# A change to a kernel

A Trainium2 kernel in raw Bass. Each change is traced through the code before it is run; then its result is given, and at the end why.

## The inputs

From the reference program:

~~~python
D_MODEL = 1024
BATCH = 1
SEQ = 512
DEPTH = 1
HEAD_DIM = 64
Q_BLOCK = 128
NSA_HEADS = 8
NSA_KV = 2
NSA_BLOCK = 64
NSA_TOPN = 16
NSA_LOCAL = 2
NSA_WINDOW = 512
NSA_CMP_HIDDEN = 256
SWA_HEADS = 8
SWA_KV = 2
SWA_WINDOW = 128
DIFF_HEADS = 4
N_EXPERTS = 64
TOP_K = 8
N_GROUPS = 8
TOPK_GROUPS = 4
EXPERT_DIM = 256
SHARED_DIM = 256
ROUTED_SCALE = 2.5
MOE_BLOCK = 128
PLE_DIM = 256
ALPHA = (2 * DEPTH) ** 0.25
BETA = (8 * DEPTH) ** -0.25
LN_EPS = 1e-5
NEG = -1e30
FORCE = 1e4
IN_SIZES = (NSA_HEADS * HEAD_DIM,) + (NSA_KV * HEAD_DIM,) * 6 + (NSA_HEADS * 3,) + \
    (SWA_HEADS * HEAD_DIM, SWA_KV * HEAD_DIM, SWA_KV * HEAD_DIM) + \
    (DIFF_HEADS * 2 * HEAD_DIM,) * 3 + (3 * D_MODEL,)
IN_COLS = sum(IN_SIZES)
kernel_name = "hybrid_nsa_swa_diff_moe_deepnorm"
~~~

The reference program's inputs, by name, type and shape:

~~~text
x: float32 [1, 512, 1024]
p: float32 [1, 1, 512, 256]
w_in: float32 [1, 1024, 6680]
nsa_pe_k: float32 [1, 64, 64]
nsa_w1_k: float32 [1, 4096, 256]
nsa_w2_k: float32 [1, 256, 64]
nsa_pe_v: float32 [1, 64, 64]
nsa_w1_v: float32 [1, 4096, 256]
nsa_w2_v: float32 [1, 256, 64]
swa_sinks: float32 [1, 8]
diff_lq1: float32 [1, 64]
diff_lk1: float32 [1, 64]
diff_lq2: float32 [1, 64]
diff_lk2: float32 [1, 64]
diff_norm_g: float32 [1, 128]
w_branch_a: float32 [1, 512, 1024]
w_branch_b: float32 [1, 512, 1024]
w_branch_c: float32 [1, 512, 1024]
w_out: float32 [1, 1024, 1024]
ln1_g: float32 [1, 1024]
ln1_b: float32 [1, 1024]
router_w: float32 [1, 1024, 64]
router_bias: float32 [1, 64]
exp_w_gate: float32 [1, 64, 1024, 256]
exp_w_up: float32 [1, 64, 1024, 256]
exp_w_down: float32 [1, 64, 256, 1024]
sh_w_gate: float32 [1, 1024, 256]
sh_w_up: float32 [1, 1024, 256]
sh_w_down: float32 [1, 256, 1024]
ple_w_proj: float32 [1, 256, 1024]
ple_w_gate: float32 [1, 1024, 1024]
ln2_g: float32 [1, 1024]
ln2_b: float32 [1, 1024]
~~~

## The kernel

This version passes the check below. Parts that the changes do not touch are left out, as marked.

~~~python
import math
import numpy as np
import concourse.bass as bass
from concourse import mybir
from contextlib import ExitStack
F32 = mybir.dt.float32
F32R = mybir.dt.float32r
BF16 = mybir.dt.bfloat16
I32 = mybir.dt.int32
U32 = mybir.dt.uint32
ALU = mybir.AluOpType
ACT = mybir.ActivationFunctionType
AXX = mybir.AxisListType.X
P = 128
T, D = 512, 1024
NT, ND = T // P, D // P
# ... lines 17 to 20 left out
F = 256
NF = F // P
# ... lines 23 to 59 left out
def build(nc, A, out):
    ctx = ExitStack()
    with ctx:
        def sem(name):
            return ctx.enter_context(nc.semaphore(name))
# ... lines 65 to 81 left out
        def at(off, n):
            return place(off, n, F32)
# ... lines 84 to 104 left out
        S = at(40960, 4096).rearrange("p (u n) -> p u n", n=T)
# ... lines 106 to 110 left out
        distc = at(51968, NT * NBLK).rearrange("p (i n) -> p i n", i=NT)
        x0 = at(32768, 4096).rearrange("p (i d) -> p i d", i=NT)
        odn = at(19200, 2048).rearrange("p (i c) -> p i c", i=NT)
        oc = at(8960, 2048).rearrange("p (j t) -> p j t", t=T)
        merged = at(11008, 4096).rearrange("p (m t) -> p m t", t=T)
# ... lines 116 to 122 stand in the diff
        ppw = at(45056, 2048).rearrange("p (k d) -> p k d", k=2)
        pn = at(47104, 1024).rearrange("p (i c) -> p i c", i=NT)
        pT = at(49152, 1024).rearrange("p (k t) -> p k t", k=2)
        rw = at(22272, 512).rearrange("p (k e) -> p k e", k=ND)
        NR = 4
        gu_at, gu_upper_at, down_at = [12288, 16384, 0, 4096], [20480, 24576], [10240, 8192]
        def gu_raw(r):
            return at(gu_at[r], 2 * ND * F)
        def gu_lower(r):
            return half_at(gu_at[r], 2 * ND * F)
        def gu_upper(r):
            return half_at(gu_upper_at[r % 2], 2 * ND * F)
        def gate_up(v):
            return v.rearrange("p (w k f) -> p w k f", w=2, k=ND)
        def down_w(r):
            return at(down_at[r % 2], NF * D).rearrange("p (k d) -> p k d", k=NF)
        xg = at(40960, 4096).rearrange("p (r d) -> p r d", r=NR)
        xgh = half_at(49152, 2048).rearrange("p (r k s) -> p r k s", r=2, k=ND)
        xgl = half_at(36864, 2048).rearrange("p (r k s) -> p r k s", r=2, k=ND)
# ... lines 142 to 147 left out
        ple_sg = at(43008, 1024).rearrange("p (r t) -> p r t", r=2)
        RW5 = at(47104, 640).bitcast(BF16).rearrange("p (e i c) -> p e i c", e=NEXP, c=5)
        posE = at(47744, 256).rearrange("p (e i) -> p e i", i=NT)
        hT = at(51200, 512).rearrange("p (r k s) -> p r k s", r=2, k=NF)
        dest = at(51712, 32).bitcast(U32).rearrange("p (i k) -> p i k", i=NT)
        def last_rows(n):
            return at(n * D, D) if n < NT * TOPK - 4 else at(40960 + (n - NT * TOPK + 4) * D, D)
# ... lines 155 to 171 left out
        before = [at(11968, 64), at(12032, 64)]
# ... lines 173 to 207 left out
        bank = [ctx.enter_context(nc.psum_tensor(f"bank{n}", [P, 512], F32)) for n in range(8)]
        x1_dram = nc.dram_tensor("x1_rows", (T, D), F32, kind="Internal").ap()
        gates_dram = nc.dram_tensor("gate_rows", (2 * D, T), F32, kind="Internal").ap()
        y_dram = nc.dram_tensor("y_rows", (YROWS, D), F32, kind="Internal").ap()
# ... lines 212 to 222 left out
        chain = sem("vector_chain")
# ... lines 224 to 232 left out
            "turned", "turned_out", "pv_done", "o_out"))
        sq_done, rms_in, rms_root, od_ready, oct_done, oct_out = (sem(n) for n in (
            "sq_done", "rms_in", "rms_root", "od_ready", "oct_done", "oct_out"))
        big_in = [sem(f"big_in{s}") for s in range(2)]
# ... lines 237 to 242 stand in the diff
        x1t_done, x1t_out, x1_stored = sem("x1t_done"), sem("x1t_out"), sem("x1_stored")
        pt_done, pt_out = sem("pt_done"), sem("pt_out")
        route_done, route_sig, sel_ready, pos_done, pos_used = (sem(n) for n in (
            "route_done", "route_sig", "sel_ready", "pos_done", "pos_used"))
        ple_done, ple_sig, ple_used = sem("ple_done"), sem("ple_sig"), sem("ple_used")
        sh_gu, sh_sig, sh_h, sh_ht, sh_hto, sh_y, sh_used = (sem(n) for n in (
            "sh_gu", "sh_sig", "sh_h", "sh_ht", "sh_hto", "sh_y", "sh_used"))
        index_chain = sem("index_chain")
        cnt_ready, hot_ready, hot_used, idx_done, idx_used = (sem(n) for n in (
            "cnt_ready", "hot_ready", "hot_used", "idx_done", "idx_used"))
# ... lines 253 to 256 left out
        e_upper, e_lower, xgl_out = sem("e_upper"), sem("e_lower"), sem("xgl_out")
# ... lines 258 to 266 left out
        row_added, out_ready, stored = sem("row_added"), sem("out_ready"), sem("stored")
        experts_done = sem("experts_done")
        w_rows = A["w_in"][0].rearrange("(k p) c -> p k c", p=P)
        w1k = A["nsa_w1_k"][0].rearrange("(a p) f -> p a f", p=P)
        w1v = A["nsa_w1_v"][0].rearrange("(a p) f -> p a f", p=P)
        def slot_of(n):
            return n % NSLOT
        def chunk(n, width=256):
            o = slot_of(n) * SLOT
            return W[:, o:o + ND * width].rearrange("p (k c) -> p k c", k=ND)
        def upper(n, width=256):
            o = upper_at[n % 2]
            return half_at(o, ND * width).rearrange("p (k c) -> p k c", k=ND)
        def lower(n, width=256):
            return half_at(slot_of(n) * SLOT, ND * width).rearrange("p (k c) -> p k c", k=ND)
# ... lines 282 to 284 left out
        def w1_chunk(w, c):
            return at(w1_at[NW1 * w + c], 2048).rearrange("p (a f) -> p a f", a=ND)
        def query_groups(n, dst):
            return [("Q", n + j // 2, (j % 2) * P, (dst, j), SCALE, j % 2) for j in range(4)]
# ... lines 289 to 295 left out
        for base, dst, scale in ((3, qc, SCALE), (5, kd, 1.0)):
            REST += [("T", REST0 + base + j // 2, (j % 2) * P, dst[:, j, :], scale, j % 2)
# ... lines 298 to 302 left out
        SPILL = 2 * ND
        REST += [("T", REST0 + NGATE0 + q // 2, (q % 2) * P,
                  gates_ring[:, q % 2, :] if q < SPILL else gates_kept[:, q - SPILL, :], 1.0, q % 2)
                 for q in range(3 * ND)]
        NCHUNK = len(IN_CHUNKS)
        def gates(n):
            return gates_kept[:, n, :] if n < ND else gates_back[:, n - ND, :]
        NXG = 2 * NT
        G0, G1 = NXG, NXG + len(FIRST)
        FREED = {desc[1]: G0 + n + 1 for n, desc in enumerate(FIRST + REST)}
# ... lines 313 to 340 left out
            return dist[:, T - n:T]
        big0 = W[:, 0:4096]
        big1 = W[:, BIG:BIG + 4096]
        bigs = [big0, big1]
# ... lines 345 to 353 stand in the diff
        def second(b, it, r):
            return NEXP // 2 * b + 2 * it + r // 2
        def turn(b, it, r):
            return NEXP * b + NR * it + r
        block = ctx.enter_context(nc.Block())
        @block.sync
        def _(sp):
# ... lines 361 to 369 left out
            for i in range(NT):
                sp.dma_start(x0[:, i, :], A["x"][0, i * P:(i + 1) * P, :]).then_inc(x_in[i], 16)
            for n in range(1, NSLOT):
                load_chunk(n)
            for w, src in enumerate((w1k, w1v)):
                for c in range(NW1):
                    sp.dma_start(w1_chunk(w, c), src[:, ND * c:ND * c + ND, :]).then_inc(w1_in[w], 16)
                load_chunk(NSLOT + w)
# ... lines 378 to 384 stand in the diff
                else:
                    sp.wait_ge(*BIG_FREED[n - 2])
                for dst, src in parts:
                    sp.dma_start(dst, src).then_inc(big_in[n % 2], 16)
            for b, name in enumerate(("w_branch_a", "w_branch_b", "w_branch_c")):
                src = A[name][0]
                if b < 2:
                    src = src.rearrange("(two j d) n -> two d j n", two=2, j=4)
                    parts = [(wb[b][DH * s:DH * s + DH], src[s]) for s in range(2)]
                else:
                    parts = [(wb[b], src.rearrange("(j p) n -> p j n", p=P))]
                big_load(B_BR + b, parts)
                if b == 1:
# ... lines 398 to 402 left out
                    sp.wait_ge(o_out, OUT0[NJ])
                    sp.dma_start(xr, A["x"][0].rearrange("(i p) d -> p i d", p=P)).then_inc(xr_in, 16)
                    sp.dma_start(ppw, A["ple_w_proj"][0].rearrange("(k p) d -> p k d", p=P)).then_inc(ppw_in, 16)
            wo = A["w_out"][0].rearrange("(k p) d -> p k d", p=P)
# ... lines 407 to 414 stand in the diff
            sp.dma_start(rbias, A["router_bias"][0:1, :].to_broadcast([P, NEXP])).then_inc(late_in, 16)
# ... lines 416 to 424 stand in the diff
                if not (isinstance(n, int) and n < NR):
                    sp.wait_ge(gu_done, n - NR + 1)
                for w, name in enumerate(("exp_w_gate", "exp_w_up")):
                    sp.dma_start(gate_up(gu_raw(r))[:, w], A[name][0, bass.ds(e, 1)].rearrange(
                        "e (p k) f -> p (e k) f", p=P)).then_inc(wgu_in[r], 16)
            def load_down(b, it, r):
                n = turn(b, it, r)
                e = NR * it + r
                if not (isinstance(n, int) and n < 2):
                    sp.wait_ge(y_done, n - 1)
                sp.dma_start(down_w(r), A["exp_w_down"][0, bass.ds(e, 1)].rearrange(
                    "e (p k) d -> p (e k) d", p=P)).then_inc(wd_in[r % 2], 16)
# ... lines 437 to 449 stand in the diff
                        load_gate_up(b, 0, r)
                for r in range(NR):
                    if b or r >= 2:
                        load_down(b, 0, r)
# ... lines 454 to 462 left out
            sp.wait_ge(cnt_ready, 1)
# ... lines 464 to 476 left out
            for i in range(NT):
                sp.wait_ge(out_ready, i + 1)
                sp.dma_start(out[0, i * P:(i + 1) * P, :], acc[:, i, :]).then_inc(stored, 16)
            sp.wait_ge(stored, 16 * NT)
        @block.gpsimd
        def _(pool):
# ... lines 483 to 515 left out
            for i in range(NT):
                pool.wait_ge(x1_ready, i + 1)
                pool.dma_start(x1_dram[i * P:(i + 1) * P, :], x1[:, i, :]).then_inc(x1_stored, 16)
# ... lines 519 to 523 left out
            pool.wait_ge(ple_used, 2 * NT)
# ... lines 525 to 529 left out
            def gather(b, it, r):
                n = turn(b, it, r)
# ... lines 532 to 539 left out
            def scatter(b, it, r):
                n = turn(b, it, r)
# ... lines 542 to 560 left out
            pool.wait_ge(cnt_ready, 1)
# ... lines 562 to 584 left out
        def _(act):
            act.dma_start(pe_raw[0:32, 0, :], A["nsa_pe_k"][0].rearrange("(l two) d -> l (two d)", two=2)).then_inc(const_in, 16)
            act.dma_start(pe_raw[0:32, 1, :], A["nsa_pe_v"][0].rearrange("(l two) d -> l (two d)", two=2)).then_inc(const_in, 16)
            act.dma_start(w2[:, 0:128].rearrange("p (f d) -> p f d", f=2),
                          A["nsa_w2_k"][0].rearrange("(f p) d -> p f d", p=P)).then_inc(const_in, 16)
            act.dma_start(w2[:, 128:256].rearrange("p (f d) -> p f d", f=2),
                          A["nsa_w2_v"][0].rearrange("(f p) d -> p f d", p=P)).then_inc(const_in, 16)
            act.dma_start(sinks, A["swa_sinks"][0:1, :].to_broadcast([P, 8])).then_inc(const_in, 16)
            for n, name in enumerate(("diff_lq1", "diff_lk1", "diff_lq2", "diff_lk2")):
                act.dma_start(lq[:, n, :], A[name][0:1, :].to_broadcast([P, DH])).then_inc(const_in, 16)
            with nc.allow_non_contiguous_dma(reason="a column of 128 gains"):
                act.dma_start(gcol, A["diff_norm_g"][0].rearrange("(p o) -> p o", o=1)).then_inc(const_in, 16)
# ... lines 597 to 610 left out
            def group_evac(n, group):
                form, _, _, dst, scale, _ = group
                src = group_bank(n)
# ... lines 614 to 617 left out
                if isinstance(dst, str):
                    w = 0 if dst == "kc" else 1
                    for kv in range(2):
                        for par in range(2):
                            last = act.activation(
                                KV[DH * par:DH * par + DH, w, :, 8 * kv:8 * kv + 8],
                                src[DH * kv:DH * kv + DH, :].rearrange(
                                    "p (n l two) -> p two l n", n=NBLK, two=2)[:, par], ACT.Copy)
                    last.then_inc(group_out, 1)
                elif form == "Q":
                    q_dst, m = dst
                    for half in range(2):
                        g, j = divmod(2 * m + half, 4)
                        last = act.activation(q_dst[DH * g:DH * g + DH, j, :], src[DH * half:DH * half + DH, :],
                                              ACT.Copy, scale=scale)
                    last.then_inc(group_out, 1)
                elif form == "V":
                    i = group[2]
                    act.activation(vs[:, i, :], src[:, 0:P], ACT.Copy)
                    act.activation(vw[:, i, :], src[:, P:2 * P], ACT.Copy)
                    act.activation(ga[:, i, :], src[:, 2 * P:2 * P + 24], ACT.Sigmoid).then_inc(group_out, 1)
                elif form == "N":
                    act.activation(dst, src[:, :].rearrange("p (i c) -> p i c", i=NT), ACT.Copy).then_inc(group_out, 1)
                elif form == "N2":
                    act.activation(dst, src[:, :].rearrange("p (i c) -> p i c", i=2), ACT.Copy).then_inc(group_out, 1)
                else:
                    act.activation(dst, src[:, :], ACT.Copy, scale=scale).then_inc(group_out, 1)
# ... lines 645 to 679 left out
            def turned_evacs(s, part):
# ... lines 681 to 686 left out
                if CLOSES[s] and part:
# ... lines 688 to 692 left out
                    else:
                        dst = ob if kind == "swa" else oa
                        act.activation(dst[rows, :, i * P:(i + 1) * P],
# ... lines 696 to 718 left out
            for n in range(24):
# ... lines 720 to 724 left out
                if n >= ND and n % 4 == 0:
                    act.wait_ge(gates_in[n // 4 - 2], 16)
                act.activation(gates(n), gates(n), ACT.Sigmoid).then_inc(sig_done, 1)
# ... lines 728 to 733 left out
            def residual(i):
                act.wait_ge(x1_ready, i + 1)
                act.activation(acc[:, i, :], x1[:, i, :], ACT.Copy, scale=ALPHA).then_inc(residual_in, 1)
# ... lines 737 to 742 left out
            for k in range(2):
                act.wait_ge(pt_done, k + 1)
                act.activation(pT[:, k, :], bank[4 + k][:, :], ACT.Copy).then_inc(pt_out, 1)
            x1t_evac(NT - 1)
# ... lines 747 to 757 stand in the diff
                if isinstance(n, int) and n < 2:
                    if n == 1:
                        act.wait_ge(sh_gu, NT)
# ... lines 761 to 771 stand in the diff
                for half in range(2):
                    act.wait_ge(xgt_done, 2 * n + half + 1)
                    if half == 0 and not (isinstance(n, int) and n < 2):
                        act.wait_ge(gu_done, n - 1)
                    act.activation(xgh[:, r % 2, 4 * half:4 * half + 4, :],
                                   bank[half][:, :].rearrange("p (k s) -> p k s", k=4), ACT.Copy).then_inc(xgt_out, 1)
            def gate_sig(b, it, r):
                n = turn(b, it, r)
# ... lines 780 to 782 left out
                act.activation(sg[:, r % 2, :], bank[2 + r % 2][:, 0:F], ACT.Sigmoid).then_inc(e_sig, 1)
            def y_evac(b, it, r):
                n = turn(b, it, r)
# ... lines 786 to 790 left out
            def expert_acts(b):
                if b:
                    weights_upper(b, 0, 0)
                    weights_upper(b, 0, 1)
                xgt_evac(b, 0, 0)
                def step(it, r, before, after=2):
# ... lines 797 to 799 left out
                    if after >= 2:
                        weights_upper(b, it + (r + 2) // NR, (r + 2) % NR)
# ... lines 802 to 813 left out
            act.wait_ge(cnt_ready, 1)
# ... lines 815 to 831 left out
        def _(dve):
            links = [0]
            in_loop = [False]
            def link(ins):
                links[0] += 1
                ins.then_inc(chain, 1)
                dve.wait_ge(chain, links[0])
            dve.memset(vcmp, 0.0)
            dve.memset(esum[:, :, :].rearrange("p r j -> p (r j)"), 0.0)
            def split_lower(n):
                dve.wait_ge(upper_ready, n + 1)
                w = width_of(n)
                dve.tensor_tensor(lower(n, w), chunk(n, w), upper(n, w), ALU.subtract).then_inc(lower_ready, 1)
            split_lower(0)
            for n in range(2 * NT):
# ... lines 847 to 849 left out
                dve.tensor_tensor(xl[cut], group_bank(n)[:, :].rearrange("p (k t) -> p k t", k=4), xh[cut],
                                  ALU.subtract).then_inc(x_low, 1)
            dve.wait_ge(const_in, 16 * 10)
            link(dve.tensor_tensor(lq[:, 0:3:2, :], lq[:, 0:3:2, :], lq[:, 1:4:2, :], ALU.mult))
            dve.tensor_reduce(lamt[:, 0:2], lq[:, 0:3:2, :], axis=AXX, op=ALU.add).then_inc(lam_dot, 1)
            dve.wait_ge(lam_exp, 1)
            link(dve.tensor_tensor(lamt[:, 0:1], lamt[:, 3:4], lamt[:, 2:3], ALU.subtract))
            dve.memset(lamv, 1.0)
            link(dve.tensor_scalar(gcol, gcol, 1.0 - LAMBDA_INIT, None, ALU.mult))
            for j in (1, 3):
                last = dve.tensor_scalar(lamv[:, j:j + 1], lamt[:, 0:1], -LAMBDA_INIT, None, ALU.add)
# ... lines 861 to 864 left out
            for w in range(2):
                dve.wait_ge(group_out, G0 + 4 + w + 1)
                dve.tensor_tensor(KV[:, w], KV[:, w], pe2[:, w, :].unsqueeze(2).to_broadcast([P, 32, 16]),
                                  ALU.add).then_inc(pe_added, 1)
            split_lower(4)
            dve.wait_ge(hc_copied, 1)
            link(dve.tensor_tensor(hcu[0:16, :], hcx[0:16, :], hcx[0:16, :], ALU.mult))
            link(dve.tensor_scalar(hcu[0:16, :], hcu[0:16, :], 0.044715, 1.0, ALU.mult, ALU.add))
            dve.tensor_tensor(hcu[0:16, :], hcu[0:16, :], hcx[0:16, :], ALU.mult).then_inc(hc_cubic, 1)
            dve.wait_ge(hc_tanh, 1)
            dve.scalar_tensor_tensor(hcu[0:16, :], hcu[0:16, :], 1.0, hcx[0:16, :], ALU.add,
                                     ALU.mult).then_inc(hc_ready, 1)
# ... lines 877 to 879 left out
            def bias_and_max(s):
# ... lines 881 to 889 left out
                for j in range(4):
                    dve.wait_ge(scored, 4 * s + j + 1)
                    last = dve.scalar_tensor_tensor(rows[:, j, 0:n], distances(kind, i, n),
                                                    -slope_of(kind, g, j), bank[j][:, 0:n],
                                                    ALU.mult, ALU.add)
# ... lines 895 to 904 left out
            def weigh(s):
# ... lines 906 to 913 left out
                if kind in ("slc", "win", "cmp"):
                    br = ("cmp", "slc", "win").index(kind)
                    gates = ga[:, i, 12 * g + br:12 * g + br + 10:3]
                    link(dve.tensor_tensor(f, f, gates, ALU.mult))
                if kind == "dif":
                    link(dve.tensor_tensor(f, f, lamv, ALU.mult))
                    for hh in range(2):
                        a, b = (S[:, 4 * (s % 2) + 2 * hh + r, 0:n] for r in range(2))
                        link(dve.tensor_scalar(b, b, f[:, 2 * hh + 1:2 * hh + 2], None, ALU.mult))
                        last = dve.scalar_tensor_tensor(a, a, f[:, 2 * hh:2 * hh + 1], b, ALU.mult, ALU.add)
                else:
                    for j in range(4):
                        row = S[:, 4 * (s % 2) + j, 0:n]
                        last = dve.tensor_scalar(row, row, f[:, j:j + 1], None, ALU.mult)
# ... lines 928 to 936 left out
            dve.tensor_scalar(ssq, ssq, 1.0 / (2 * DH), EPS, ALU.mult, ALU.add).then_inc(rms_in, 1)
            dve.wait_ge(rms_root, 1)
            link(dve.reciprocal(rms, rms))
            for n in range(16):
                row = odn[:, n // 4, P * (n % 4):P * (n % 4) + P]
                last = dve.tensor_scalar(row, row, rms[:, n:n + 1], None, ALU.mult)
            last.then_inc(od_ready, 1)
            for n in range(24):
# ... lines 945 to 947 left out
                dst = merged[:, m, :] if n < 8 else mtmp[:, n % 2, :]
                ins = dve.tensor_tensor(dst, bank[n % 4][:, :], gates(n), ALU.mult)
                ins.then_inc(branch_used, 1)
                if n >= 8:
                    dve.wait_ge(branch_used, n + 1)
# ... lines 953 to 959 stand in the diff
                link(dve.bn_aggr(mv, stats))
                if root > 1:
                    dve.wait_ge(root_ready, root - 1)
                dve.tensor_scalar(var_e, mv[:, 1:2], EPS, None, ALU.add).then_inc(var_ready, 1)
# ... lines 964 to 971 stand in the diff
                    cols = slice(512 * half, 512 * half + 512)
                    dve.wait_ge(att_done, 2 * i + half + 1)
                    last = dve.scalar_tensor_tensor(z[:, i % 2, cols], xr[:, i, cols], ALPHA,
                                                    bank[2 * (i % 2) + half][:, :], ALU.mult, ALU.add)
# ... lines 976 to 983 stand in the diff
            for i in range(NT):
                for g in range(NGRP):
                    last = dve.max(g8[:, i, g, :], bi[:, i, GSZ * g:GSZ * g + GSZ])
            link(last)
            link(dve.tensor_tensor(gs[:, :, 0:NGRP], g8[:, :, :, 0], g8[:, :, :, 1], ALU.add))
# ... lines 989 to 996 left out
            link(dve.tensor_scalar(gneg, gmask, -1.0, 1e30, ALU.add, ALU.mult))
            def by_expert(t):
                return t.rearrange("p i (g c) -> p i g c", g=NGRP)
            for i in range(NT):
                gb = gmask[:, i, :].unsqueeze(2).to_broadcast([P, NGRP, GSZ])
                last = dve.tensor_tensor(by_expert(m1)[:, i], by_expert(bi)[:, i], gb, ALU.mult)
            link(last)
            for i in range(NT):
                gb = gneg[:, i, :].unsqueeze(2).to_broadcast([P, NGRP, GSZ])
                last = dve.tensor_tensor(by_expert(m1)[:, i], by_expert(m1)[:, i], gb, ALU.add)
# ... lines 1007 to 1015 left out
            link(dve.tensor_tensor(ws, sc, sel, ALU.mult))
            link(dve.tensor_reduce(wsum, ws, axis=AXX, op=ALU.add))
            link(dve.reciprocal(wrec, wsum))
            for i in range(NT):
                last = dve.tensor_scalar(ws[:, i, :], ws[:, i, :], wrec[:, i:i + 1], ROUTED_SCALE,
                                         ALU.mult, ALU.mult)
# ... lines 1022 to 1026 left out
            link(dve.tensor_tensor(wr1, ws, part(2), ALU.subtract))
            link(dve.tensor_copy(part(3), wr1))
            link(dve.tensor_tensor(part(4), wr1, part(3), ALU.subtract))
            def ple(n):
                half, i = n // NT, n % NT
                cols = slice(512 * half, 512 * half + 512)
                dve.wait_ge(ple_sig, n + 1)
                ins = dve.tensor_tensor(ple_sg[:, n % 2, :], ple_sg[:, n % 2, :], bank[2 + n % 2][:, :], ALU.mult)
# ... lines 1035 to 1043 stand in the diff
            count = bank[7][:, 256:320]
            link(dve.tensor_copy(before[0], count))
            link(dve.tensor_scalar(minus_p, slot_row[:, 0:1], -1.0, None, ALU.mult))
            for step in range(6):
                a, b, w = before[step % 2], before[(step + 1) % 2], 1 << step
                dve.tensor_copy(b[:, 0:w], a[:, 0:w])
                link(dve.tensor_tensor(b[:, w:], a[:, w:], a[:, 0:NEXP - w], ALU.add))
            link(dve.tensor_tensor(slot_row, slot_row, before[0], ALU.add))
            link(dve.tensor_tensor(slot_row, slot_row, count, ALU.subtract))
            dve.tensor_scalar(posE.rearrange("p e i -> p i e"), pos1, -1.0, None, ALU.add)
            for i in range(NT):
                last = dve.tensor_tensor(dd[:, i, :], sel[:, i, :], slot_row, ALU.mult)
            link(last)
            link(dve.tensor_tensor(dd, dd, pos1, ALU.add))
# ... lines 1058 to 1060 left out
            link(dve.tensor_scalar(d8, d8, minus_p, -1.0, ALU.add, ALU.add))
            link(dve.tensor_copy(dest, d8))
            link(dve.tensor_reduce(cmax, bank[7][:, 256:320], axis=AXX, op=ALU.max))
            dve.tensor_copy(cnt, cmax).then_inc(cnt_ready, 1)
            dve.nop().then_inc(pos_used, 1)
# ... lines 1066 to 1072 left out
            def index_tables(b):
# ... lines 1074 to 1077 left out
                dve.tensor_tensor(IDX, IDX, t5[:, :, 1], ALU.add).then_inc(index_chain, 1)
                dve.tensor_reduce(WG, t5[:, :, 2:5], axis=AXX, op=ALU.add)
                dve.wait_ge(index_chain, 7 * b + 2)
                dve.tensor_scalar(IDX, IDX, 1024.0, None, ALU.add).then_inc(index_chain, 1)
                dve.wait_ge(index_chain, 7 * b + 3)
                dve.tensor_scalar(IDY, IDX, float(T), 65536.0, ALU.is_ge, ALU.mult).then_inc(index_chain, 1)
                dve.wait_ge(index_chain, 7 * b + 4)
                dve.tensor_tensor(IDY, IDY, slot_row, ALU.add).then_inc(index_chain, 1)
                dve.wait_ge(index_chain, 7 * b + 5)
                dve.tensor_scalar(IDY, IDY, float(CAP * b), None, ALU.add).then_inc(index_chain, 1)
                dve.wait_ge(index_chain, 7 * b + 6)
                dve.tensor_scalar(posE, posE, -float(CAP), None, ALU.add).then_inc(index_chain, 1)
                dve.wait_ge(index_chain, 7 * b + 7)
                dve.nop().then_inc(idx_used, 1)
            def index_pass(b):
                with dve.Fori(0, NEXP // 4) as it:
                    for r in range(4):
                        n = turn(b, it, r)
# ... lines 1096 to 1113 left out
            for i in range(NT):
# ... lines 1115 to 1117 left out
                link(dve.tensor_tensor(sg[:, i % 2, :], sg[:, i % 2, :], bank[i % 2][:, 0:F], ALU.mult))
                dve.tensor_tensor(h[:, i % 2, :], sg[:, i % 2, :], bank[i % 2][:, F:2 * F], ALU.mult).then_inc(sh_h, 1)
# ... lines 1120 to 1122 left out
                dve.tensor_copy(hT[:, i % 2], bank[4][:, 0:256].rearrange("p (k s) -> p k s", k=NF)).then_inc(sh_hto, 1)
                if i < 2:
                    hots(NT + 2 * i + 1)
                for half in range(2):
                    cols = slice(512 * half, 512 * half + 512)
                    dve.wait_ge(sh_y, i + 1)
                    last = dve.tensor_tensor(acc[:, i, cols], acc[:, i, cols], bank[2 + half][:, :], ALU.add)
                last.then_inc(sh_used, 1)
                if i == 1:
# ... lines 1132 to 1140 stand in the diff
                if not (isinstance(n, int) and n < 2):
# ... lines 1142 to 1150 stand in the diff
                    dve.wait_ge(xgt_out, 2 * n + half + 1)
                    dve.tensor_tensor(xgl[:, r % 2, 4 * half:4 * half + 4, :],
                                      bank[half][:, :].rearrange("p (k s) -> p k s", k=4),
                                      xgh[:, r % 2, 4 * half:4 * half + 4, :], ALU.subtract).then_inc(xgl_out, 1)
            silu = sem("silu")
            def hidden_all(b, it, r):
                n = turn(b, it, r)
# ... lines 1158 to 1160 left out
                dve.tensor_tensor(sg[:, r % 2, :], sg[:, r % 2, :], bank[2 + r % 2][:, 0:F],
                                  ALU.mult).then_inc(silu, 1)
                dve.wait_ge(silu, n + 1)
                dve.tensor_tensor(h[:, r % 2, :], sg[:, r % 2, :], bank[2 + r % 2][:, F:2 * F],
                                  ALU.mult).then_inc(h_ready, 1)
            def hidden_evac(b, it, r):
                n = turn(b, it, r)
# ... lines 1168 to 1170 left out
                dve.tensor_copy(hT[:, r % 2], bank[4][:, 0:256].rearrange("p (k s) -> p k s", k=NF)).then_inc(ht_out, 1)
            def expert_vectors(b):
                if b:
                    index_pass(b)
# ... lines 1175 to 1182 stand in the diff
                    hidden_all(b, it, r)
                    if after >= 1:
                        rows_lower(b, it + (r + 1) // NR, (r + 1) % NR)
                    if more:
                        tokens_of(it + 1, r)
                    if after >= 2:
                        weights_lower(b, it + (r + 2) // NR, (r + 2) % NR)
# ... lines 1190 to 1201 left out
            dve.wait_ge(cnt_ready, 1)
# ... lines 1203 to 1217 left out
            def flink(ins):
                links_f[0] += 1
                ins.then_inc(final, 1)
                dve.wait_ge(final, links_f[0])
            for i in range(NT):
                for k in range(TOPK):
                    n = i * TOPK + k
                    dve.wait_ge(row_in[n % NROW], 16 * (n // NROW + 1))
                    dve.tensor_tensor(acc[:, i, :], acc[:, i, :], last_rows(n), ALU.add).then_inc(row_added, 1)
                    dve.wait_ge(row_added, n + 1)
                for c in range(2):
                    last = dve.bn_stats(stats[:, c, :], acc[:, i, 512 * c:512 * c + 512])
                flink(last)
                flink(dve.bn_aggr(mv, stats))
                dve.tensor_scalar(var_e, mv[:, 1:2], EPS, None, ALU.add).then_inc(var_ready, 1)
# ... lines 1233 to 1240 stand in the diff
            pe.wait_ge(pool_const, 13)
            for n in range(2 * NT):
                i, half = n // 2, n % 2
                if half == 0:
# ... lines 1245 to 1251 left out
            def products(dst, stationary, moving):
                (sh, sl), (mh, ml) = stationary, moving
                for k in range(ND):
                    mm(dst, sh(k), mh(k), start=(k == 0), stop=False)
                    mm(dst, sh(k), ml(k), start=False, stop=False)
                    last = mm(dst, sl(k), mh(k), start=False, stop=(k == ND - 1))
                return last
            def group(n, desc):
# ... lines 1260 to 1267 left out
                else:
                    tiles, c0, width = {"N": (range(NT), col, P), "N2": (range(col, col + 2), 0, 2 * P),
                                        "V": (range(col, col + 1), 0, width_of(c))}[form]
                    for a, i in enumerate(tiles):
# ... lines 1272 to 1283 left out
            for w in range(2):
                pe.wait_ge(pe_added, w + 1)
                pe.wait_ge(w1_in[w], 16 * NW1)
                for c in range(NW1):
                    for a in range(ND):
                        la = c * ND + a
                        last = mm(bank[4][0:16, 256 * w:256 * w + 256], KV[:, w, la, :], w1_chunk(w, c)[:, a, :],
                                  start=(la == 0), stop=(la == NW1 * ND - 1))
# ... lines 1292 to 1322 left out
            def turn_and_value(s, between):
# ... lines 1324 to 1328 left out
                def transposes(n, a):
                    if n >= 2:
                        pe.wait_ge(turned_out, n - 1)
                    for q in range(nb if kind == "dif" else 4):
                        if kind == "dif":
                            src = S[:, 4 * (s % 2) + 2 * a, q * P:(q + 1) * P]
                        else:
                            src = S[:, 4 * (s % 2) + q, a * P:(a + 1) * P]
                        last = pe.transpose(bank[4 + n % 2][:, q * P:(q + 1) * P], src, ident)
# ... lines 1338 to 1376 left out
            for n in range(24):
                b, m = n // 8, n % 8
                if m == 0:
                    pe.wait_ge(big_in[b % 2], big_count(B_BR + b))
# ... lines 1381 to 1392 left out
                src = (oa, ob, oc)[b]
                for j in range(4):
                    last = mm(bank[n % 4][:, :], wb[b][:, j, m * P:(m + 1) * P], src[:, j, :],
# ... lines 1396 to 1398 left out
            def att_out(i):
                for half in range(2):
                    if i == 0:
                        pe.wait_ge(big_in[(B_WO + half) % 2], big_count(B_WO + half))
                    if i >= 2:
                        pe.wait_ge(att_used, 2 * (i - 2) + half + 1)
                    for m in range(ND):
                        last = mm(bank[2 * (i % 2) + half][:, :], merged[:, m, i * P:(i + 1) * P],
                                  wo_h[half][:, m, :], start=(m == 0), stop=(m == ND - 1))
                    last.then_inc(att_done, 1)
            def x1_turn(i):
                pe.wait_ge(x1_ready, i + 1)
                for half in range(2):
# ... lines 1412 to 1415 left out
                    for k in range(4):
                        last = pe.transpose(bank[4 + half][:, k * P:(k + 1) * P],
                                            x1[:, i, (4 * half + k) * P:(4 * half + k + 1) * P], ident)
                    last.then_inc(x1t_done, 1)
            for i in range(NT):
# ... lines 1421 to 1427 stand in the diff
                    last = pe.transpose(bank[4 + k][:, i * P:(i + 1) * P], pn[:, i, k * P:(k + 1) * P], ident)
                last.then_inc(pt_done, 1)
            def route(i):
                for k in range(ND):
                    last = mm(bank[6][:, NEXP * i:NEXP * i + NEXP], x1T[:, k, i * P:(i + 1) * P], rw[:, k, :],
                              start=(k == 0), stop=(k == ND - 1))
# ... lines 1434 to 1455 left out
            def indices(batch):
                if batch == 0:
                    pe.wait_ge(pos_used, 1)
# ... lines 1459 to 1462 left out
            for n in range(2 * NT):
# ... lines 1464 to 1466 left out
                if n >= 2:
                    pe.wait_ge(ple_used, n - 1)
                else:
                    pe.wait_ge(att_used, 2 * NT)
                if i == 0:
                    pe.wait_ge(big_in[(B_PG + half) % 2], big_count(B_PG + half))
                for k in range(ND):
                    mm(bank[n % 2][:, :], x1T[:, k, i * P:(i + 1) * P], pg_h[half][:, k, :],
                       start=(k == 0), stop=(k == ND - 1))
                for k in range(2):
                    last = mm(bank[2 + n % 2][:, :], pT[:, k, i * P:(i + 1) * P],
                              ppw[:, k, 512 * half:512 * half + 512], start=(k == 0), stop=(k == 1))
                last.then_inc(ple_done, 1)
                if n > NT:
                    indices(n - NT - 1)
# ... lines 1482 to 1488 stand in the diff
                    last = mm(bank[i % 2][:, :].rearrange("p (w f) -> p w f", w=2), x1T[:, k, i * P:(i + 1) * P],
                              sgu[:, :, k, :], start=(k == 0), stop=(k == ND - 1))
                last.then_inc(sh_gu, 1)
            shared_up(0)
            indices(NT - 1)
            for i in range(NT):
# ... lines 1495 to 1497 left out
                if i >= 1:
                    pe.wait_ge(sh_hto, i)
                for k in range(NF):
                    last = pe.transpose(bank[4][:, k * P:(k + 1) * P], h[:, i % 2, k * P:(k + 1) * P], ident)
# ... lines 1502 to 1508 stand in the diff
                    for k in range(NF):
                        last = mm(bank[2 + half][:, :], hT[:, i % 2, k, :], sdn[:, k, 512 * half:512 * half + 512],
                                  start=(k == 0), stop=(k == NF - 1))
                last.then_inc(sh_y, 1)
# ... lines 1513 to 1519 left out
            def index_pass(b):
                pe.wait_ge(idx_used, b)
                with pe.Fori(0, NEXP // 4) as it:
                    for r in range(4):
                        index_of(r, 4 * it + r, turn(b, it, r))
                pe.wait_ge(hot_used, NEXP * (b + 1))
                pe.sem_inc(idx_done, 1)
            def rows_turn(b, it, r):
                n = turn(b, it, r)
                pe.wait_ge(gathered[r], 16 * (NEXP // NR * b + it + 1))
                for half in range(2):
                    if not (isinstance(n, int) and n < 1):
                        pe.wait_ge(xgl_out, 2 * n - 1 + half)
                    for k in range(4):
                        kk = 4 * half + k
                        last = pe.transpose(bank[half][:, k * P:(k + 1) * P], xg[:, r, kk:D:ND], ident)
                    last.then_inc(xgt_done, 1)
            def up(b, it, r, ks_):
                n = turn(b, it, r)
                wh, wl = gate_up(gu_upper(r)), gate_up(gu_lower(r))
                if ks_[0] == 0:
                    pe.wait_ge(xgl_out, 2 * n + 2)
                    pe.wait_ge(e_lower, n + 1)
                    if not (isinstance(n, int) and n < 2):
                        pe.wait_ge(h_ready, n - 1)
                dst = bank[2 + r % 2][:, :].rearrange("p (w f) -> p w f", w=2)
                for k in ks_:
                    mm(dst, xgh[:, r % 2, k, :], wh[:, :, k, :], start=(k == 0), stop=False)
                    mm(dst, xgh[:, r % 2, k, :], wl[:, :, k, :], start=False, stop=False)
                    last = mm(dst, xgl[:, r % 2, k, :], wh[:, :, k, :], start=False, stop=(k == ND - 1))
                if ks_[-1] == ND - 1:
                    last.then_inc(gu_done, 1)
            def hidden_turn(b, it, r):
                n = turn(b, it, r)
# ... lines 1554 to 1556 left out
                for k in range(NF):
                    last = pe.transpose(bank[4][:, k * P:(k + 1) * P], h[:, r % 2, k:F:NF], ident)
                last.then_inc(ht_done, 1)
            def down(b, it, r):
                n = turn(b, it, r)
# ... lines 1562 to 1566 left out
                for half in range(2):
                    for k in range(NF):
                        last = mm(bank[5 + half][:, :], hT[:, r % 2, k, :], dn[:, k, 512 * half:512 * half + 512],
                                  start=(k == 0), stop=(k == NF - 1))
                last.then_inc(y_done, 1)
            def expert_products(b):
# ... lines 1573 to 1575 left out
                def step(it, r, before, after=True):
# ... lines 1577 to 1579 left out
                    up(b, it, r, range(4, ND))
# ... lines 1581 to 1595 left out
            pe.wait_ge(cnt_ready, 1)
# ... lines 1597 to 1609 left out
_INS = ["x", "p", "w_in", "nsa_pe_k", "nsa_w1_k", "nsa_w2_k", "nsa_pe_v", "nsa_w1_v", "nsa_w2_v", "swa_sinks",
        "diff_lq1", "diff_lk1", "diff_lq2", "diff_lk2", "diff_norm_g", "w_branch_a", "w_branch_b", "w_branch_c",
        "w_out", "ln1_g", "ln1_b", "router_w", "router_bias", "exp_w_gate", "exp_w_up", "exp_w_down",
        "sh_w_gate", "sh_w_up", "sh_w_down", "ple_w_proj", "ple_w_gate", "ln2_g", "ln2_b"]
def kernel(**inputs):
# ... lines 1615 to 1624 left out
    out = nc.dram_tensor("out_0_dram", (1, T, D), F32, kind="ExternalOutput").ap()
# ... lines 1626 to 1628 left out
~~~

## The check

Each version is built for the chip and then run in the instruction-level simulator with its race detector on. The run must end, and the outputs must be finite and agree with the reference within bounds. A version can fail by a data race, a semaphore race, a deadlock, NaN or inf, wrong values, a read of memory that it has not written, or a refusal by the build. The simulator fills memory that was never written with NaN and refuses most reads of bytes that still belong to an earlier tile.

## Change 1, to the kernel above

~~~diff
--- before.py
+++ after.py
@@ -116,7 +116,8 @@
         xr = at(15104, 4096).rearrange("p (i d) -> p i d", i=NT)
         x1 = at(28672, 4096).rearrange("p (i d) -> p i d", i=NT)
         acc = at(32768, 4096).rearrange("p (i d) -> p i d", i=NT)
-        lnp = at(36864, 4096).rearrange("p (w d) -> p w d", w=4)
+        ln1 = at(36864, 2048).rearrange("p (w d) -> p w d", w=2)
+        ln2 = at(38912, 2048).rearrange("p (w d) -> p w d", w=2)
         x1T = at(24576, 4096).rearrange("p (k t) -> p k t", t=T)
         z = at(40960, 2048).rearrange("p (r d) -> p r d", r=2)
         mtmp = at(43008, 1024).rearrange("p (r t) -> p r t", r=2)
@@ -237,6 +238,7 @@
         sig_done, branch_done, branch_used, merged_ready = (sem(n) for n in (
             "sig_done", "branch_done", "branch_used", "merged_ready"))
         xr_in, late_in, ppw_in = sem("xr_in"), sem("late_in"), sem("ppw_in")
+        sgu_in, sdn_in, ln2_in = sem("sgu_in"), sem("sdn_in"), sem("ln2_in")
         att_done, att_used, var_ready, root_ready, x1_ready = (sem(n) for n in (
             "att_done", "att_used", "var_ready", "root_ready", "x1_ready"))
         residual_in = sem("residual_in")
@@ -345,9 +347,9 @@
         wb = [bigs[b % 2].rearrange("p (j d) -> p j d", j=4) for b in range(3)]
         wo_h = [bigs[1].rearrange("p (k d) -> p k d", k=ND), bigs[0].rearrange("p (k d) -> p k d", k=ND)]
         pg_h = [bigs[1].rearrange("p (k d) -> p k d", k=ND), bigs[0].rearrange("p (k d) -> p k d", k=ND)]
-        sgu = bigs[1].rearrange("p (w k f) -> p w k f", w=2, k=ND)
-        sdn = bigs[0][:, 0:2048].rearrange("p (k d) -> p k d", k=NF)
-        B_BR, B_WO, B_PG, B_SG, B_SD = 0, 3, 5, 7, 8
+        sgu = at(36864, 4096).rearrange("p (w k f) -> p w k f", w=2, k=ND)
+        sdn = at(45056, 2048).rearrange("p (k d) -> p k d", k=NF)
+        B_BR, B_WO, B_PG = 0, 3, 5
         BIG_DMAS = [2, 2, 1, 1, 1, 1, 1, 2, 1]
         def big_count(n):
             return 16 * sum(BIG_DMAS[m] for m in range(n % 2, n + 1, 2))
@@ -378,7 +380,7 @@
             for n in range(NSLOT + 2, NCHUNK):
                 load_chunk(n)
             BIG_FREED = [(branch_done, 8), (branch_done, 16), (branch_done, 24), (att_done, 2 * NT - 1),
-                         (att_done, 2 * NT), (ple_done, NT), (ple_done, 2 * NT)]
+                         (att_done, 2 * NT)]
             def big_load(n, parts):
                 if n < 2:
                     sp.wait_ge(group_done, G1 + len(REST))
@@ -407,8 +409,8 @@
             big_load(B_WO, [(wo_h[0], wo[:, :, 0:512])])
             big_load(B_WO + 1, [(wo_h[1], wo[:, :, 512:1024])])
             sp.wait_ge(merged_ready, 1)
-            for n, name in enumerate(("ln1_g", "ln1_b", "ln2_g", "ln2_b")):
-                sp.dma_start(lnp[:, n, :], A[name][0:1, :].to_broadcast([P, D])).then_inc(late_in, 16)
+            for n, name in enumerate(("ln1_g", "ln1_b")):
+                sp.dma_start(ln1[:, n, :], A[name][0:1, :].to_broadcast([P, D])).then_inc(late_in, 16)
             sp.wait_ge(branch_done, 24)
             sp.dma_start(pn, A["p"][0, 0].rearrange("(i p) c -> p i c", p=P)).then_inc(late_in, 16)
             sp.dma_start(rw, A["router_w"][0].rearrange("(k p) e -> p k e", p=P)).then_inc(late_in, 16)
@@ -416,9 +418,9 @@
             pg = A["ple_w_gate"][0].rearrange("(k p) d -> p k d", p=P)
             big_load(B_PG, [(pg_h[0], pg[:, :, 0:512])])
             big_load(B_PG + 1, [(pg_h[1], pg[:, :, 512:1024])])
-            big_load(B_SG, [(sgu[:, w], A[name][0].rearrange("(k p) f -> p k f", p=P))
-                            for w, name in enumerate(("sh_w_gate", "sh_w_up"))])
-            big_load(B_SD, [(sdn, A["sh_w_down"][0].rearrange("(k p) d -> p k d", p=P))])
+            sp.wait_ge(x1_ready, NT)
+            for w, name in enumerate(("sh_w_gate", "sh_w_up")):
+                sp.dma_start(sgu[:, w], A[name][0].rearrange("(k p) f -> p k f", p=P)).then_inc(sgu_in, 16)
             def load_gate_up(b, it, r):
                 n = turn(b, it, r)
                 e = NR * it + r
@@ -437,13 +439,17 @@
             sp.wait_ge(route_done, 1)
             load_gate_up(0, 0, 0)
             load_gate_up(0, 0, 1)
-            sp.wait_ge(pos_used, 1)
+            sp.wait_ge(cnt_ready, 1)
             load_down(0, 0, 0)
-            sp.wait_ge(sh_gu, NT)
+            sp.wait_ge(ple_done, NT)
             load_down(0, 0, 1)
             load_gate_up(0, 0, 3)
-            sp.wait_ge(sh_y, NT)
+            sp.wait_ge(ple_done, 2 * NT)
+            sp.dma_start(sdn, A["sh_w_down"][0].rearrange("(k p) d -> p k d", p=P)).then_inc(sdn_in, 16)
             load_gate_up(0, 0, 2)
+            sp.wait_ge(sh_gu, NT)
+            for n, name in enumerate(("ln2_g", "ln2_b")):
+                sp.dma_start(ln2[:, n, :], A[name][0:1, :].to_broadcast([P, D])).then_inc(ln2_in, 16)
             def expert_loads(b):
                 if b:
                     for r in range(NR):
@@ -747,11 +753,6 @@
             residual(NT - 1)
             act.wait_ge(route_done, 1)
             act.activation(sc, bank[6][:, 0:256].rearrange("p (i e) -> p i e", i=NT), ACT.Sigmoid).then_inc(route_sig, 1)
-            for n in range(2 * NT):
-                act.wait_ge(ple_done, n + 1)
-                if n >= 2:
-                    act.wait_ge(ple_used, n - 1)
-                act.activation(ple_sg[:, n % 2, :], bank[n % 2][:, :], ACT.Sigmoid).then_inc(ple_sig, 1)
             def weights_upper(b, it, r):
                 n = turn(b, it, r)
                 act.wait_ge(wgu_in[r], 32 * (NEXP // NR * b + it + 1))
@@ -761,11 +762,16 @@
                 else:
                     act.wait_ge(gu_done, n - 1)
                 act.activation(gu_upper(r), gu_raw(r), ACT.Copy).then_inc(e_upper, 1)
+            for n in range(2 * NT):
+                act.wait_ge(ple_done, n + 1)
+                if n >= 2:
+                    act.wait_ge(ple_used, n - 1)
+                act.activation(ple_sg[:, n % 2, :], bank[n % 2][:, :], ACT.Sigmoid).then_inc(ple_sig, 1)
+                if n == 1:
+                    weights_upper(0, 0, 0)
             for i in range(NT):
                 act.wait_ge(sh_gu, i + 1)
                 act.activation(sg[:, i % 2, :], bank[i % 2][:, 0:F], ACT.Sigmoid).then_inc(sh_sig, 1)
-                if i == 1:
-                    weights_upper(0, 0, 0)
             weights_upper(0, 0, 1)
             def xgt_evac(b, it, r):
                 n = turn(b, it, r)
@@ -953,7 +959,7 @@
                     last = dve.tensor_tensor(merged[:, m, :], merged[:, m, :], mtmp[:, n % 2, :], ALU.add)
                     if n == 23:
                         last.then_inc(merged_ready, 1)
-            def layer_norm(src, dst, w, root):
+            def layer_norm(src, dst, root):
                 for c in range(2):
                     last = dve.bn_stats(stats[:, c, :], src[:, 512 * c:512 * c + 512])
                 link(last)
@@ -964,8 +970,8 @@
                 dve.wait_ge(root_ready, root)
                 link(dve.reciprocal(rstd, rstd))
                 link(dve.tensor_scalar(dst, src, mv[:, 0:1], rstd, ALU.subtract, ALU.mult))
-                link(dve.tensor_tensor(dst, dst, lnp[:, w, :], ALU.mult))
-                return dve.tensor_tensor(dst, dst, lnp[:, w + 1, :], ALU.add)
+                link(dve.tensor_tensor(dst, dst, ln1[:, 0, :], ALU.mult))
+                return dve.tensor_tensor(dst, dst, ln1[:, 1, :], ALU.add)
             dve.wait_ge(xr_in, 16)
             for i in range(NT):
                 for half in range(2):
@@ -976,8 +982,8 @@
                     last.then_inc(att_used, 1)
                 dve.wait_ge(att_used, 2 * i + 2)
                 if i == 0:
-                    dve.wait_ge(late_in, 16 * 7)
-                layer_norm(z[:, i % 2, :], x1[:, i, :], 0, i + 1).then_inc(x1_ready, 1)
+                    dve.wait_ge(late_in, 16 * 5)
+                layer_norm(z[:, i % 2, :], x1[:, i, :], i + 1).then_inc(x1_ready, 1)
             dve.wait_ge(route_sig, 1)
             dve.memset(gs[:, :, NGRP:NGRP + 4], -1e30)
             link(dve.tensor_tensor(bi, sc, rbias.unsqueeze(1).to_broadcast([P, NT, NEXP]), ALU.add))
@@ -1035,9 +1041,14 @@
                 link(ins)
                 dve.tensor_tensor(acc[:, i, cols], acc[:, i, cols], ple_sg[:, n % 2, :],
                                   ALU.add).then_inc(ple_used, 1)
+            def weights_lower(b, it, r):
+                dve.wait_ge(e_upper, turn(b, it, r) + 1)
+                dve.tensor_tensor(gu_lower(r), gu_raw(r), gu_upper(r), ALU.subtract).then_inc(e_lower, 1)
             dve.wait_ge(residual_in, NT)
             for n in range(NT):
                 ple(n)
+                if n == NT - 2:
+                    weights_lower(0, 0, 0)
             dve.wait_ge(pos_done, 1)
             posp = bank[7][:, 0:256].rearrange("p (i e) -> p i e", i=NT)
             link(dve.scalar_tensor_tensor(pos1, posp, 1.0, sel, ALU.add, ALU.mult))
@@ -1132,9 +1143,6 @@
                     index_tables(0)
                     for r in range(NR):
                         tokens_of(0, r)
-                if i == 2:
-                    dve.wait_ge(e_upper, 1)
-                    dve.tensor_tensor(gu_lower(0), gu_raw(0), gu_upper(0), ALU.subtract).then_inc(e_lower, 1)
             def rows_of(b, it, r):
                 n = turn(b, it, r)
                 e = NR * it + r
@@ -1142,9 +1150,6 @@
                     dve.wait_ge(scattered[r % 2], 16 * second(b, it, r))
                 dve.tensor_copy(idyr[:, r:r + 1], IDY[:, bass.ds(e, 1)])
                 dve.tensor_copy(wgr[:, r:r + 1], WG[:, bass.ds(e, 1)]).then_inc(ycol_ready, 1)
-            def weights_lower(b, it, r):
-                dve.wait_ge(e_upper, turn(b, it, r) + 1)
-                dve.tensor_tensor(gu_lower(r), gu_raw(r), gu_upper(r), ALU.subtract).then_inc(e_lower, 1)
             def rows_lower(b, it, r):
                 n = turn(b, it, r)
                 for half in range(2):
@@ -1175,8 +1180,8 @@
                     for r in range(NR):
                         tokens_of(0, r)
                     weights_lower(b, 0, 0)
+                rows_lower(b, 0, 0)
                 weights_lower(b, 0, 1)
-                rows_lower(b, 0, 0)
                 def step(it, r, before, after=2, more=True):
                     if before is not None:
                         hidden_evac(b, *before)
@@ -1233,8 +1238,10 @@
                 dve.wait_ge(root_ready, NT + i + 1)
                 flink(dve.reciprocal(rstd, rstd))
                 flink(dve.tensor_scalar(acc[:, i, :], acc[:, i, :], mv[:, 0:1], rstd, ALU.subtract, ALU.mult))
-                flink(dve.tensor_tensor(acc[:, i, :], acc[:, i, :], lnp[:, 2, :], ALU.mult))
-                dve.tensor_tensor(acc[:, i, :], acc[:, i, :], lnp[:, 3, :], ALU.add).then_inc(out_ready, 1)
+                if i == 0:
+                    dve.wait_ge(ln2_in, 32)
+                flink(dve.tensor_tensor(acc[:, i, :], acc[:, i, :], ln2[:, 0, :], ALU.mult))
+                dve.tensor_tensor(acc[:, i, :], acc[:, i, :], ln2[:, 1, :], ALU.add).then_inc(out_ready, 1)
         @block.tensor
         def _(pe):
             mm = pe.matmul
@@ -1421,7 +1428,7 @@
                 att_out(i)
                 if i >= 1:
                     x1_turn(i - 1)
-            pe.wait_ge(late_in, 16 * 7)
+            pe.wait_ge(late_in, 16 * 5)
             for k in range(2):
                 pe.wait_ge(x1t_out, 2 * (NT - 2) + k + 1)
                 for i in range(NT):
@@ -1482,7 +1489,7 @@
             pe.wait_ge(ple_used, 2 * NT)
             def shared_up(i):
                 if i == 0:
-                    pe.wait_ge(big_in[B_SG % 2], big_count(B_SG))
+                    pe.wait_ge(sgu_in, 32)
                 if i >= 2:
                     pe.wait_ge(sh_h, i - 1)
                 for k in range(ND):
@@ -1502,7 +1509,7 @@
                 last.then_inc(sh_ht, 1)
                 pe.wait_ge(sh_hto, i + 1)
                 if i == 0:
-                    pe.wait_ge(big_in[B_SD % 2], big_count(B_SD))
+                    pe.wait_ge(sdn_in, 16)
                 else:
                     pe.wait_ge(sh_used, i)
                 for half in range(2):
~~~

### Trace

1. Hunks in order.
- a. `lnp` is split into `ln1` [36864, 38912) and `ln2` [38912, 40960).
- b. New semaphores `sgu_in`, `sdn_in`, `ln2_in`.
- c. `sgu` moves to [36864, 40960), `sdn` to [45056, 47104); `B_SG`, `B_SD` go.
- d. `BIG_FREED` loses two `ple_done` entries.
- e. The early load brings only `ln1`, on `late_in`.
- f. `sgu` loads after `x1_ready >= NT`; two `big_load` calls go.
- g. SP waits before the first expert loads change; `sdn` and `ln2` loads are added.
- h, i. The ACT `ple` loop moves below `weights_upper`; `weights_upper(0, 0, 0)` runs at `ple` n == 1.
- j. `layer_norm` reads `ln1`.
- k. DVE `late_in` wait 112 becomes 80.
- l, m, n. `weights_lower` is defined earlier; `weights_lower(0, 0, 0)` runs after `ple(2)`; the old `i == 2` block goes.
- o. `rows_lower(b, 0, 0)` precedes `weights_lower(b, 0, 1)`.
- p. The final norm waits `ln2_in >= 32` and reads `ln2`.
- q, r, s. PE waits `late_in >= 80`, `sgu_in >= 32`, `sdn_in >= 16`.

2. Counts. `late_in`: two `ln1` loads, `pn`, `rw`, `rbias` give 5 × 16 = 80, the full total. `sgu_in` 32, `sdn_in` 16, `ln2_in` 32 are also full totals. `big_load` now runs for n = 0..6, so `BIG_FREED[n - 2]` reaches index 4 of five entries. `big_count(6)` = 16 × (2+1+1+1) uses no entry past 6.

3. Does the `sgu` load overwrite `ln1` early? `sgu[:, 0]` covers [36864, 38912). The last reader is the `ALU.add` with `ln1[:, 1, :]` at i = 3, which carries `x1_ready`; the multiply before it is `link`ed. `sp.wait_ge(x1_ready, NT)` closes it.

4. Does the `sdn` load overwrite `ppw` early? Both are [45056, 47104). The `ppw` matmuls carry `ple_done` on their last one; the Trainium skill (TensorE: Matmul & The Clock Gate) states that matmuls finish in program order. `sp.wait_ge(ple_done, 2 * NT)` precedes the load. PE reads after `sdn_in >= 16`. `RW5` starts at 47104, just past the end.

5. `ln2` load against `sgu`. It overwrites `sgu[:, 1]`, read by `shared_up(0..3)`; `sp.wait_ge(sh_gu, NT)` orders it after the fourth.

6. Does `ln2` survive the expert loop? `xgl = half_at(36864, 2048)` is viewed as r=2, k=8, s. The write `xgl[:, r % 2, 4*half:4*half+4, :]` takes `bank[half]` as k=4, so s = 128 and the view holds 2 × 8 × 128 = 2048 elements. `half_at` is left out. Its other uses size it: `gu_upper_at` = [20480, 24576] with n = 4096, and `gu_lower` over `gu_raw`. With n 16-bit elements `xgl` takes 1024 words; with n words, as `at`, it ends at 38912. Either way it stops short of `ln2`. `xg` starts at 40960, where `ln2` ends.

7. `xgl` against `sgu[:, 0]`. `rows_lower` waits `xgt_out`, which follows `xgt_done` from PE transposes issued after all `shared_up` matmuls. A transpose is a matmul, so the order of step 4 applies; `shared_up(3)` must be issued by trip 3 of the loop that needs `sh_h` = 4.

8. `last_rows(n)` against `ln2`. `NT * TOPK - 4` = 28: n = 0 is [0, 1024), n = 27 ends at 28672, n = 28..31 cover [40960, 45056). None touches [38912, 40960).

9. `load_down(0, 0, 0)` writes `down_w(0)` = [10240, 12288), which contains `before` at [11968, 12096). The old wait was `pos_used`, the new one `cnt_ready`. In DVE order, `link(slot_row + before[0])` is the last printed read of `before`; later `dve.tensor_copy(cnt, cmax).then_inc(cnt_ready, 1)` follows several links, and the `nop` with `pos_used` comes directly after it. The engine-attached increment covers the same earlier reads. Other tensors in that range are declared in lines left out.

10. Which `pg_h` lies where? `big0` is `W[0:4096]`; `gu_raw(2)` is [0, 4096). `pg_h[1]` = `bigs[0]`, read at n = 4..7 (half = 1). `load_gate_up(0, 0, 2)` follows `ple_done >= 8`. Closed. `pg_h[0]` = `bigs[1]` at `BIG`, whose value is left out; the old code loaded `gu_raw(3)` [4096, 8192) and `down_w(1)` [8192, 10240) only after `sgu` in `bigs[1]` was consumed, which places `bigs[1]` there. It is read at n = 0..3, and `sp.wait_ge(ple_done, NT)` precedes both loads.

11. The earlier `weights_upper(0, 0, 0)`. It writes `gu_upper(0)` from 20480, 4096 words, ending at 24576 and covering `rw` [22272, 22784). For n = 0 the printed branch has no wait beyond `act.wait_ge(wgu_in[0], 32)`. That load follows `sp.wait_ge(route_done, 1)`, and ACT itself has already passed `act.wait_ge(route_done, 1)`, so the `rw` reads in `route` are complete. `x1T` starts at 24576 and is untouched by slot 0; slot 1 keeps `act.wait_ge(sh_gu, NT)`. `merged` and `xr` in [11008, 19200) were consumed before `x1_ready` = 4. Lines 155 to 171 and 173 to 207, which declare most of the routing tensors, are left out, so an overlap with [20480, 24576) cannot be checked.

12. The earlier `weights_lower(0, 0, 0)`. It waits `e_upper >= 1`, then writes `gu_lower(0)` at 12288 over `gu_raw(0)`, the same instruction as the removed block. The removed block held only that wait. `before` ends at 12096, below it. The neighbours `ple(2)` and `ple(3)` touch `acc`, `ple_sg` and banks 2, 3, disjoint. `e_lower` order: 1 here, 2 from `weights_lower(0, 0, 1)`, matching `pe.wait_ge(e_lower, n + 1)`.

13. Deadlock? ACT at n = 1 needs `wgu_in[0]`; SP reaches that load after `BIG_FREED` on `att_done`, `x1_ready` = 4 and `route_done`. None depends on `ple_sig`, provided `route` precedes the PE `ple` loop, as ACT's order of `route_done` before `ple_done` indicates. DVE: `ple(2)` needs `ple_sig` = 3, after ACT's `weights_upper`, so `e_upper` = 1 is already due. SP then waits `cnt_ready`, which DVE gives after `ple(3)`, `pos_done` and the index work, none needing later SP loads. `ple_done` 4 and 8 need only `big_in`. `sdn` is issued before `sp.wait_ge(sh_gu, NT)`, so PE's `sdn_in` wait at trip 0 is met while `sh_gu` is still climbing. `load_gate_up(0, 0, r)` with integer n < 4 and `load_down` with n < 2 have no inner waits.

14. The swap in `expert_vectors`. `rows_lower(b, 0, 0)` waits `xgt_out` 2n+1, 2n+2, from `xgt_evac(b, 0, 0)`, which ACT runs after `weights_upper(b, 0, 1)`. That call waits `sh_gu` or `gu_done >= n - 1`, not `e_lower` of turn n+1. `up(b, 0, 0)` needs `xgl_out` and `e_lower >= n + 1`, both earlier. For b = 1, n = 64: `xgt_evac` waits `gu_done >= 63`, from the previous pass. No cycle forms.

15. Weighing. Each moved load has a wait on the last printed reader of its bytes, each count is a full total, and no wait cycle was found. The riskiest new accesses are the `ln2` load over `sgu[:, 1]`, closed by `sp.wait_ge(sh_gu, NT)`, and the early `gu_upper(0)` write, closed for `rw` by `act.wait_ge(route_done, 1)`. The remaining risk is a race with tensors declared in omitted lines. The forecast is a pass.

Verdict before the run: it passes the check (chance of passing: 66 in 100).

### Result

The version passed the check.

## Why change 1 passed

A near version failed with a data race:

~~~text
RaceCondition: Single-core race (core 0)
WRITE(floats_10240_2048) without proper synchronization with prior op READ(floats_11688_1) which is DVE instruction #726, but this WRITE is only synchronized with DVE instructions through #725. The current op is SDMA packets on HWDGE queue of SP (qSPDynamicHW) engines 0,1,2,3,4,5,6,7,8,9,10,11,12,13,14,15 (#66 on engine 0).
Prior Instruction I-5127 : DVE TensorCopy wait:S[vector_chain]>=173 out=[dt.int32@small_set+960:[[1024, 128], [1, 1]]] in=[dt.float32@floats_11688_1_set:[[1, 128], [1, 1]]]  update:S[cnt_ready]++1
[cut]
~~~

From that version to this one:

~~~diff
--- before.py
+++ after.py
@@ -440,5 +440,5 @@
             load_gate_up(0, 0, 0)
             load_gate_up(0, 0, 1)
-            sp.wait_ge(pos_used, 1)
+            sp.wait_ge(cnt_ready, 1)
             load_down(0, 0, 0)
             sp.wait_ge(ple_done, NT)
~~~

The tightest spot is `load_down(0, 0, 0)`, which writes `down_w(0)` = [10240, 12288). The near version's message names that write, `floats_10240_2048`, against a read of `floats_11688_1` by the TensorCopy that updates `cnt_ready`. That is `dve.tensor_copy(cnt, cmax).then_inc(cnt_ready, 1)`, so `cmax` sits at 11688; its declaration is left out.

The near version waited on `pos_used`, raised by `dve.nop()` right after the copy. The Trainium skill (PSUM — Partial Sum Buffer) states that a nop runs on the sequencer, so its increment can fire while earlier engine work is in flight; an increment on the producing instruction, or on a drain, marks completion. The message agrees: the write was synchronized through #725, and the copy is #726. `sp.wait_ge(cnt_ready, 1)` waits on the copy itself.

The kernel before the change had the same `pos_used` wait. There `big_load(B_SD, ...)` had already waited `(ple_done, 2 * NT)`. PE reaches that count only after `pe.wait_ge(ple_used, n - 1)` at n = 7, that is `ple_used` = 6. This needs `ple(5)`, which likely follows the copy on DVE, in left-out lines. The change moves that load and its wait below `load_down(0, 0, 0)`, so that write needs a wait of its own that covers the copy. Behaviour on the chip: not run.

The trace in hindsight. Step 9 checked the deciding line but for the wrong reason: it tested `before`, while the access at risk was the copy's read at 11688. Its "covers the same earlier reads" holds for `before` but misses the difference that decides: `cnt_ready` also covers the copy (#726), and the nop's `pos_used` covers only through #725. The protection lost when the `(ple_done, 2 * NT)` wait moved below `load_down(0, 0, 0)` was never traced.

Step 13, "need only `big_in`", is false: PE also waits `att_used` = 8, `ple_used` up to 6, and `pos_used` in `indices(0)`.

Steps 6, 7, 10 and 11 rested on left-out lines (`half_at`, the shared loop, `BIG`, routing tensors); the simulator found no race there. Step 15 ranked other accesses as riskiest.

To carry over. When a change removes a load together with its wait, or moves both later, check which later DMA writes on that queue were covered by that wait. Then check that each remaining wait is raised by the last reading instruction itself, by a later engine instruction of the same engine, by a drain, or by an engine that had itself waited for one of these before, and not by a trailing `nop` with no wait on that read and no drain before it.
